# A change to a kernel

A Trainium2 kernel in raw Bass. Each change is traced through the code before it is run; then its result is given, and at the end why.

## The inputs

From the reference program:

~~~python
D_MODEL = 2048
BATCH = 1
SEQ = 256
DEPTH = 1
CTX_LEN = 256
GRID_W = 64
N_BRANCH = 4
BRANCH_W = D_MODEL // N_BRANCH
GROUP_W = 128
N_GROUPS = BRANCH_W // GROUP_W
N_IN_SLICES = 8
IN_W = N_IN_SLICES * BRANCH_W
POOL_WINDOWS = (2, 4, 8, 16)
CHUNK = 128
CONV_W = 4
LRU_C = 8.0
NA_HEADS = N_GROUPS
NA_HEAD_DIM = GROUP_W
NA_WIN_R = 8
NA_WIN_C = 16
D_FF = -(-(8 * D_MODEL) // (3 * 256)) * 256
EPS = 1e-6
NEG_INF = -1e30
kernel_name = "hybrid_pool_sgu_rglru_natten_gated_merge"
_drawn_inputs = setup_inputs
def setup_inputs(seed: int = 0) -> dict:
    key = jax.random.key(seed)
    ks = jax.random.split(key, 32)
    f32 = jnp.float32
    D = D_MODEL
    def nrm(k, shape, std):
        return jax.random.normal(k, shape, f32) * std
    a_c = jax.random.uniform(ks[21], (DEPTH, 2, BRANCH_W), f32, 0.9, 0.999)
    a_base = a_c ** (1.0 / LRU_C)
    return {
        "x": nrm(ks[0], (BATCH, SEQ, D), 1.0),
        "c": nrm(ks[1], (BATCH, D), 1.0),
        "ctx": nrm(ks[2], (BATCH, CTX_LEN, D), 1.0),
        "c_ctx": nrm(ks[3], (D,), 1.0),
        "w_mod": nrm(ks[4], (DEPTH, D, 6 * D), 0.5 * D ** -0.5),
        "b_mod": nrm(ks[5], (DEPTH, 6 * D), 0.02),
        "g_mix": 1.0 + nrm(ks[6], (DEPTH, D), 0.02),
        "g_ffn": 1.0 + nrm(ks[7], (DEPTH, D), 0.02),
        "g_final": 1.0 + nrm(ks[8], (D,), 0.02),
        "w_in": nrm(ks[9], (DEPTH, D, IN_W), D ** -0.5),
        "w_pool": nrm(ks[10], (DEPTH, N_GROUPS, GROUP_W, GROUP_W), GROUP_W ** -0.5),
        "pool_scale": 1.0 + nrm(ks[11], (DEPTH, BRANCH_W), 0.1),
        "gmlp_ln_g": 1.0 + nrm(ks[12], (DEPTH, BRANCH_W), 0.02),
        "w_sp": nrm(ks[13], (DEPTH, N_GROUPS, CHUNK, CHUNK), CHUNK ** -0.5),
        "b_sp": 1.0 + nrm(ks[14], (DEPTH, N_GROUPS, CHUNK), 0.1),
        "conv_w": nrm(ks[15], (DEPTH, CONV_W, BRANCH_W), CONV_W ** -0.5),
        "conv_b": nrm(ks[16], (DEPTH, BRANCH_W), 0.02),
        "w_rg": nrm(ks[17], (DEPTH, 2, N_GROUPS, GROUP_W, GROUP_W), GROUP_W ** -0.5),
        "b_rg": nrm(ks[18], (DEPTH, 2, BRANCH_W), 0.1),
        "w_ig": nrm(ks[19], (DEPTH, 2, N_GROUPS, GROUP_W, GROUP_W), GROUP_W ** -0.5),
        "b_ig": nrm(ks[20], (DEPTH, 2, BRANCH_W), 0.1),
        "lru_lam": jnp.log(a_base) - jnp.log1p(-a_base),
        "rpb": nrm(ks[22], (DEPTH, NA_HEADS, 2 * NA_WIN_R - 1, 2 * NA_WIN_C - 1), 0.1),
        "w_branch": nrm(ks[23], (DEPTH, N_BRANCH, BRANCH_W, D), BRANCH_W ** -0.5),
        "w_gate": nrm(ks[24], (DEPTH, D, N_BRANCH, D), D ** -0.5),
        "w_out": nrm(ks[25], (DEPTH, D, D), D ** -0.5),
        "w_ffn_gate": nrm(ks[26], (DEPTH, D, D_FF), D ** -0.5),
        "w_ffn_up": nrm(ks[27], (DEPTH, D, D_FF), D ** -0.5),
        "w_ffn_down": nrm(ks[28], (DEPTH, D_FF, D), D_FF ** -0.5),
    }
def setup_inputs(seed=0):
    import zlib
    import numpy as np
    out = dict(_drawn_inputs(seed))
    spreads = {}
    factors = {'g_mix': 5.79,
     'g_ffn': 33.597,
     'g_final': 23.021,
     'pool_scale': 14.576,
     'gmlp_ln_g': 67.16,
     'b_sp': 14.015,
     'b_rg': 23.971,
     'b_ig': 20.673,
     'rpb': 200.0,
     'conv_b': 10.387}
    for name, (base, spread) in spreads.items():
        noise = np.random.default_rng([zlib.crc32(name.encode()), seed]).standard_normal(out[name].shape)
        drawn = base * np.exp(spread * noise) if base else spread * noise
        out[name] = __import__('jax').numpy.asarray(drawn.astype(out[name].dtype))
    for name, factor in factors.items():
        out[name] = (out[name] * factor).astype(out[name].dtype)
    return out
~~~

## The kernel

This version passes the check below. Parts that the changes do not touch are left out, as marked.

~~~python
from contextlib import ExitStack
import numpy as np
import concourse.bass as bass
from concourse import mybir
F32 = mybir.dt.float32
F32R = mybir.dt.float32r
ALU = mybir.AluOpType
ACT = mybir.ActivationFunctionType
AX_X = mybir.AxisListType.X
P = 128
D = 2048
T = 256
KT = D // P
BW = 512
# ... lines 15 to 18 left out
RING = 4
PC = 2 * BW
GRID = 64
WIN_R, WIN_C = 8, 16
POOL_WINDOWS = (2, 4, 8, 16)
PAD = 8
ZW = T + 2 * PAD
CONV = 4
LW = T + CONV
EPS = 1e-6
# ... lines 29 to 36 stand in the diff
FFN0 = OUT0 + 4 * 8
LOOP0 = FFN0 + 16
LAST0 = LOOP0 + (FC - 1) * 24
# ... lines 40 to 48 stand in the diff
class Own:
    def __init__(self, eng, sem):
        self.eng, self.sem, self.n, self.i, self.per = eng, sem, 0, None, 0
    def did(self, ins):
        ins.then_inc(self.sem, 1)
        self.n += 1
        return ins
    def wait(self, back=0):
        n = self.n - back
        self.eng.wait_ge(self.sem, n if self.i is None else n + self.i * self.per)
# ... lines 59 to 65 left out
def build(nc, x, c, ctx, c_ctx, w_mod, b_mod, g_mix, g_ffn, g_final, w_in, w_pool, pool_scale,
# ... lines 67 to 69 left out
    with ctxs:
# ... lines 71 to 75 left out
        HI = sb("HI", [P, RING, PC], F32R)
        LO = sb("LO", [P, RING, PC], F32R)
        H = sb("H", [P, 2, KT, 2, T], F32R)
# ... lines 79 to 81 left out
        SC = sb("SC", [P, KT, 4], F32R)
        SCF = sb("SCF", [P, 2, KT])
        CST = sb("CST", [P, CST_N])
        IDENT = CST[:, 0:P]
        PA = sb("PA", [P, P])
        PB = sb("PB", [P, PB_N])
        MC1 = sb("MC1", [P, 2 * KT, 2])
        A1 = sb("A1", [P, KT, 2])
# ... lines 90 to 92 left out
        EPSC = sb("EPSC", [P, 1])
        ST = sb("ST", [P, 64])
        LRC = sb("LRC", [P, 8, 8])
        RSTD = sb("RSTD", [P, T])
        ATT = sb("ATT", [P, 8704])
        XT = ATT[:, 0:8192].rearrange("p (s k t) -> p s k t", s=2, k=KT)
        PAROW = ATT[:, 8192:8320]
        PBROW = ATT[0:PB_N, 8320:8448]
# ... lines 101 to 104 left out
        TB = ATT[:, 5120:6656].rearrange("p (h j n) -> p h j n", h=G4, j=6)
        PT = ATT[:, 6656:8704].rearrange("p (h j t) -> p h j t", h=2, j=4)
        S4 = ATT[:, 0:4096].rearrange("p (n e) -> p n e", n=NB)
        MG = ATT[:, 4096:8192].rearrange("p (f e) -> p f e", f=4)
        LT = ATT[:, 4096:8192].rearrange("p (u a e) -> p u a e", u=2, a=4)
        ACC = ATT[:, 0:4096].rearrange("p (n e) -> p n e", n=4)
        SG = ATT[:, 4096:5120]
        TG = ATT[:, 5120:6144]
# ... lines 113 to 119 stand in the diff
        U = BR[:, 3104:4128].rearrange("p (g t) -> p g t", g=G4)
        V = BR[:, 4128:5152].rearrange("p (s n) -> p s n", s=2)
        ZP = BR[:, 5152:6240].rearrange("p (g w) -> p g w", g=G4)
        Z = BR[:, 6240:7264].rearrange("p (b e) -> p b e", b=2)
        YF = BR[:, 7264:8288].rearrange("p (g t) -> p g t", g=G4)
        PR = BR[:, 6240:8288].rearrange("p (u e) -> p u e", u=4)
        SW = BR[:, 8288:11360].rearrange("p (m n) -> p m n", m=24)
        WSPT = BR[:, 11360:11872].rearrange("p (g n) -> p g n", g=G4)
# ... lines 128 to 133 left out
        MR = BR[:, 8192:10240].rearrange("p (s e) -> p s e", s=2)
# ... lines 135 to 137 left out
        ps = ctxs.enter_context(nc.psum_tensor("ps", [P, 8, BW], F32))
# ... lines 139 to 142 left out
        toeplitz = nc.dram_tensor("toeplitz_rows", [NB * NDR * GRID * PITCH], F32, kind="Internal").ap()
        landed = [sem(f"piece_landed{s}") for s in range(RING)]
        hi_done = sem("hi_done")
        lo_done = sem("lo_done")
        used = sem("piece_used")
        own_a, own_v = sem("act_own"), sem("dve_own")
        S = {}
        def s(name):
            if name not in S:
                S[name] = sem(name)
            return S[name]
        def view(w):
            return w.rearrange("(q t p) n -> p q t n", t=2, p=P)
        v_mod, v_in, v_out = view(w_mod[0]), view(w_in[0]), view(w_out[0])
        v_gate = w_gate[0].rearrange("(q t p) b n -> p q t (b n)", t=2, p=P)
        v_branch = w_branch[0].rearrange("b (q t p) n -> p (b q) t n", t=2, p=P)
        v_fg, v_fu, v_fd = view(w_ffn_gate[0]), view(w_ffn_up[0]), view(w_ffn_down[0])
        block = ctxs.enter_context(nc.Block())
        @block.sync
        def _(sp):
            def piece(p, j, view, q, col):
# ... lines 164 to 175 stand in the diff
                with sp.Fori(0, NB) as n:
                    for j in range(8):
                        piece(base + n * 8 + j, j, v_gate, j, n * D + f * BW)
            def branches(f, base):
                for j in range(8):
                    piece(base + 32 + j, j, v_branch, j, f * BW)
            with sp.Fori(0, 4) as f:
# ... lines 183 to 191 left out
            with sp.Fori(1, FC) as m:
# ... lines 193 to 195 left out
                for j in range(8):
                    sp.wait_ge(lo_done, base + 8 + j + 1)
                    sp.dma_start(RAW[:, j % RING, :].rearrange("p (t n) -> p t n", t=2),
                                 v_fd[:, bass.ds(m * 2 - 2 + j % 2, 1), :, j // 2 * BW:j // 2 * BW + BW])\
                        .then_inc(landed[j % RING], 16)
                for j in range(8):
                    piece(base + 16 + j, j, v_fu, j, m * BW)
            for j in range(8):
                piece(LAST0 + j, j, v_fd, 2 * FC - 2 + j % 2, j // 2 * BW)
            for t in range(2):
                sp.wait_ge(s("out_rows"), 4 * (t + 1))
                sp.dma_start(out[0, t * P:(t + 1) * P, :], OTOK[:, t, :]).then_inc(s(f"stored{t}"), 16)
            for t in range(2):
# ... lines 209 to 220 stand in the diff
                    (PBROW, PB_BR, b_rg[0].rearrange("k (a n) -> (k a) n", n=P)),
                    (PBROW, PB_BI, b_ig[0].rearrange("k (a n) -> (k a) n", n=P)),
                    (PBROW, PB_LAM, lru_lam[0].rearrange("k (a n) -> (k a) n", n=P)),
                    (PBROW, PB_GF, g_final.rearrange("(a n) -> a n", n=P))]
            for dst, r0, src in rows:
                n = src.shape[0]
                pool.dma_start(dst[r0:r0 + n, :], src).then_inc(s("rows_in"), 16)
# ... lines 228 to 232 left out
            pool.dma_start(toeplitz.rearrange("(r c m) -> r c m", r=NB * NDR, c=GRID),
                           RP.unsqueeze(1).to_broadcast([NB * NDR, GRID, PITCH])).then_inc(s("toeplitz_out"), 16)
            pool.wait_ge(s("h_free"), 1)
            for i, (m0, src) in enumerate(((0, w_pool[0]), (4, w_sp[0]), (8, w_rg[0].rearrange("a g p n -> (a g) p n")),
                                           (16, w_ig[0].rearrange("a g p n -> (a g) p n")))):
                n = src.shape[0]
                pool.dma_start(SW[:, m0:m0 + n, :], src.rearrange("m p n -> p m n")).then_inc(s("small_in"), 16)
            pool.dma_start(LNG, gmlp_ln_g.to_broadcast([P, BW])).then_inc(s("small_in"), 16)
            pool.dma_start(BSP, b_sp.rearrange("a g n -> a (g n)").to_broadcast([P, BW])).then_inc(s("small_in"), 16)
# ... lines 242 to 244 left out
            for half in range(2):
                for h in range(NB):
                    src = bass.AP(toeplitz.tensor, (h * NDR + 1 - half) * GRID * PITCH + GRID - 1,
                                  [[PITCH - 1, GRID], [GRID * PITCH, 6], [1, GRID]])
                    pool.dma_start(TB[half * GRID:(half + 1) * GRID, h, :, :], src).then_inc(s("tb_in"), 16)
            def mod_piece(r, j, m):
                pool.wait_ge(s("mod_used"), r + 1)
                pool.dma_start(MR[:, j % 2, :].rearrange("p (t n) -> p t n", t=2),
                               v_mod[:, j, :, bass.ds(2 * D + m * BW, BW)]).then_inc(s(f"mod_landed{j % 2}"), 16)
# ... lines 254 to 256 left out
            with pool.Fori(0, 16) as m:
                for j in range(8):
                    mod_piece(m * 8 + j, j, m)
        @block.scalar
        def _(act):
            own = Own(act, own_a)
            def high(base4, j):
                act.wait_ge(landed[j % RING], base4 * 16 + 16 * (j // 4 + 1))
# ... lines 265 to 294 stand in the diff
                if sl in (S_K, S_VAL, S_Q) and n < 2:
                    act.wait_ge(s("h_lo"), 8)
                if sl == S_K:
                    i = act.activation(KTT, ps[:, 0:4, :], ACT.Copy)
                elif sl == S_VAL:
                    i = act.activation(VAL, ps[:, 4:8, :], ACT.Copy)
                elif sl == S_Q:
                    i = act.activation(flat(ATT[:, 4096:5120]), pair(0), ACT.Copy, scale=float(P) ** -0.5)
# ... lines 303 to 317 left out
            def gate(f, n, b):
                act.wait_ge(used, f * BLK + (MIX0 + 8 * n + 8 + 4))
# ... lines 320 to 325 left out
                act.activation(flat(S4[:, n, :]), pair(b), ACT.Sigmoid).then_inc(s("gate_read"), 1)
            def straight(w):
# ... lines 328 to 333 left out
                if w == 63:
                    act.wait_ge(s("v_stats"), 1)
                    act.activation(ST[:, 32:34], ST[:, 28:32].rearrange("p (t e) -> p t e", e=2)[:, :, 1], ACT.Sqrt,
                                   bias=EPSC[:, 0:1]).then_inc(s("v_std"), 1)
                for half, w0 in enumerate((ATT_A, ATT_B)):
                    if w == w0 + 4:
                        for u in range(4):
                            act.wait_ge(s("row_max"), 4 * half + u + 1)
                            act.activation(PR[:, u, :], ps[:, 4 + u, :], ACT.Exp, bias=ST[:, 8 + u:9 + u],
                                           accum_out=ST[:, 12 + u:13 + u]).then_inc(s("exps"), 1)
# ... lines 344 to 355 left out
                if w == 76:
                    act.wait_ge(s("pool_mm"), 1)
                    for g in range(G4):
                        act.activation(Y[:, g, 0, :], ps[:, 4 + g // 2, g % 2 * T:g % 2 * T + T], ACT.Copy,
                                       scale=PB[:, PB_PS + g:PB_PS + g + 1]).then_inc(s("pool_hi"), 1)
                    act.wait_ge(s("sgu_float"), 1)
                    act.activation(Y[:, 4:8, 0, :], YF, ACT.Copy).then_inc(s("sgu_hi"), 1)
                if w == 70:
                    act.wait_ge(s("gelu_arg"), 1)
                    act.activation(S4[:, 3, :], S4[:, 3, :], ACT.Sigmoid, scale=2.0 * (2.0 / np.pi) ** 0.5).then_inc(s("gelu_sig"), 1)
                for g in range(G4):
                    if w == LRU_0 + LRU_STEP * g + 4:
                        for d in range(2):
# ... lines 369 to 375 left out
                            act.activation(LT[:, d, 0, :], ps[:, 4 + 2 * d, :], ACT.Sigmoid, bias=PB[:, PB_BR + col:PB_BR + col + 1]).then_inc(s("lru_r"), 1)
                            act.activation(LT[:, d, 1, :], ps[:, 5 + 2 * d, :], ACT.Sigmoid, bias=PB[:, PB_BI + col:PB_BI + col + 1]).then_inc(s("lru_i"), 1)
                        for d in range(2):
# ... lines 379 to 381 left out
                            act.activation(LT[:, d, 2, :], LT[:, d, 0, :], ACT.Tanh, scale=LRC[:, 6, col:col + 1]).then_inc(s("lru_t"), 1)
                            act.activation(LT[:, d, 3, :], LT[:, d, 0, :], ACT.Exp, scale=LRC[:, 7, col:col + 1]).then_inc(s("lru_e"), 1)
                        for d in range(2):
                            act.wait_ge(s("lru_w"), 2 * g + d + 1)
                            act.activation(LT[:, d, 3, :], LT[:, d, 3, :], ACT.Sqrt, scale=4.0).then_inc(s("lru_s"), 1)
                        act.wait_ge(s("lru_float"), g + 1)
# ... lines 388 to 394 stand in the diff
                for w in range(BLK):
                    high(f * (BLK // 4) + (MIX0 + w) // 4, w % 4)
                    if w in (11, 19, 27, 35):
                        n = (w - 11) // 8
                        gate(f, n, 2 * (n % 2))
            def merged_high(f):
                act.wait_ge(s("merge_add"), 4 * f + 4)
                act.wait_ge(used, MIX0 + 3 * BLK + 32 + 4)
# ... lines 403 to 406 left out
            for b in range(8):
                act.wait_ge(s("x_turned_again"), b + 1)
                act.activation(XM[:, b % 4 * 4:b % 4 * 4 + 4, b // 4 * P:b // 4 * P + P],
                               ps[:, 4 + b % 4, :].rearrange("p (k t) -> p k t", k=4), ACT.Copy).then_inc(s("xm_set"), 1)
            def square(n):
# ... lines 412 to 414 left out
                act.activation(SQ, XM[:, 4 * n:4 * n + 4, :], ACT.Square).then_inc(s("sq"), 1)
# ... lines 416 to 422 left out
            act.activation(RSTD[:, :], ps[:, 6, 0:T], ACT.Sqrt, bias=EPSC[:, 0:1], scale=1.0 / D).then_inc(s("rms2"), 1)
# ... lines 424 to 453 left out
            for n in range(4):
                act.wait_ge(s("xf_new"), n + 1)
                act.wait_ge(s("sq_used"), 4 + n)
                act.activation(SQ, XM[:, 4 * n:4 * n + 4, :], ACT.Square).then_inc(s("sqf"), 1)
            act.wait_ge(s("sq_used"), 8)
            act.activation(RSTD[:, :], ps[:, 6, 0:T], ACT.Sqrt, bias=EPSC[:, 0:1], scale=1.0 / D).then_inc(s("rms3"), 1)
            for b in range(8):
                act.wait_ge(s("y_turned"), b + 1)
                act.activation(OTOK[:, b // 4, b % 4 * BW:b % 4 * BW + BW], ps[:, b % 4, :], ACT.Copy).then_inc(s("out_rows"), 1)
        @block.vector
        def _(dve):
            own = Own(dve, own_v)
            tt, ts, stt = dve.tensor_tensor, dve.tensor_scalar, dve.scalar_tensor_tensor
            def low(p, j):
                dve.wait_ge(hi_done, p + 1)
                tt(LO[:, j % RING, :], RAW[:, j % RING, :], HI[:, j % RING, :], ALU.subtract).then_inc(lo_done, 1)
            dve.memset(EPSC[:, :], EPS).then_inc(lo_done, 1)
            dve.memset(ONES[:, :], 1.0).then_inc(lo_done, 1)
            dve.memset(ST[:, 48:49], 0.0).then_inc(lo_done, 1)
            dve.memset(ST[:, 49:50], 0.0).then_inc(lo_done, 1)
# ... lines 474 to 539 stand in the diff
            own.did(dve.memset(ZP[:, :, 0:PAD], 0.0))
            own.did(dve.memset(ZP[:, :, PAD + T:ZW], 0.0))
            def split_low(hi_sem, n, lo, src, hi_ap, done):
                dve.wait_ge(s(hi_sem), n)
                tt(lo, src, hi_ap, ALU.subtract).then_inc(s(done), 1)
            def straight(w):
                if w == 30:
                    dve.wait_ge(s("tb_in"), 16 * 8)
                    tt(TB.rearrange("p h j n -> p (h j) n"), TB.rearrange("p h j n -> p (h j) n"),
                       CST[:, CST_MASK:CST_MASK + GRID].unsqueeze(1).to_broadcast([P, 24, GRID]), ALU.add).then_inc(s("tb"), 1)
                for half, w0 in enumerate((ATT_A, ATT_B)):
                    if w == w0 + 4:
                        for u in range(4):
                            dve.wait_ge(s("scores"), 4 * half + u + 1)
                            dve.reduce_max(ST[:, 8 + u:9 + u], ps[:, 4 + u, :], AX_X, negate=True).then_inc(s("row_max"), 1)
                    if w == w0 + 6:
# ... lines 556 to 559 left out
                        for u in range(4):
                            ts(PR[:, u, :], PR[:, u, :], ST[:, 12 + u:13 + u], None, ALU.mult).then_inc(s("probs"), 1)
# ... lines 562 to 583 left out
                if w == 65:
# ... lines 585 to 588 left out
                    for g, win in enumerate(POOL_WINDOWS):
                        src, o, lo_, hi_ = ZP[:, g, :], 1, 1, ZW
# ... lines 591 to 632 left out
                for g in range(G4):
                    if w == LRU_0 + LRU_STEP * g + 4:
# ... lines 635 to 661 left out
                        own.did(tt(HS, LT[:, 0, 2, T:2 * T], LT[:, 1, 2, T:2 * T], ALU.add)); own.wait()
                        tt(HS, HS, LG[:, g * T:g * T + T], ALU.mult).then_inc(s("lru_float"), 1)
# ... lines 664 to 680 left out
            def merge(f, n, b):
                dve.wait_ge(used, f * BLK + (MIX0 + 34 + 2 * n + 4))
                dve.wait_ge(s("gate_read"), f * 4 + (n + 1))
                m = flat(MG[:, f, :]) if isinstance(f, int) else MG[:, bass.ds(f, 1), :].rearrange("p o (b e) -> p (o b) e", b=2)
                if n == 0:
                    tt(m, pair(b), flat(S4[:, n, :]), ALU.mult).then_inc(s("merge_read"), 1)
                    dve.wait_ge(s("merge_read"), f * 4 + (n + 1))
                    dve.memset(ST[:, 54:55], 0.0).then_inc(s("merge_add"), 1)
                else:
                    tt(flat(S4[:, n, :]), pair(b), flat(S4[:, n, :]), ALU.mult).then_inc(s("merge_read"), 1)
# ... lines 691 to 697 stand in the diff
                    merge(0, (w - 101) // 2, (w - 101) % 4)
            dve.wait_ge(s("lru_lo"), 4)
            dve.memset(ST[:, 55:56], 0.0).then_inc(s("mod_used"), 1)
            dve.memset(ST[:, 56:57], 0.0).then_inc(s("mod_used"), 1)
            dve.memset(ST[:, 57:58], 0.0).then_inc(s("branches_made"), 1)
            def mod_piece(r, j, land, acc, first):
                dve.wait_ge(s(f"mod_landed{j % 2}"), land)
                for t in range(2):
                    k = 2 * j + t
                    src, sc = MR[:, j % 2, t * BW:(t + 1) * BW], SCF[:, 0, k:k + 1]
# ... lines 708 to 713 left out
                dve.memset(ST[:, 58:59], 0.0).then_inc(s("mod_used"), 1)
# ... lines 715 to 718 left out
            with dve.Fori(1, 4) as f:
                own.enter(f, 1, 4 * 16 + 4)
                for w in range(BLK):
                    low(f * BLK + (MIX0 + w), w % 4)
                    if w < 32:
                        n, j = w // 8, w % 8
                        mod_piece(None, j, (f - 1) * 256 + (n * 64 + 16 * (j // 2 + 1)), ACCM[:, n % 2, :], j == 0)
                        if j == 7:
                            dve.memset(ST[:, 59:60], 0.0).then_inc(s("acc_made"), 1)
# ... lines 728 to 835 left out
            for n in range(4):
                down(FC - 1, n, LAST0 + 2 * n + 1)
                dve.wait_ge(s("down_read"), 4 * FC + n + 1)
                for k in range(4):
                    kk = 4 * n + k
# ... lines 841 to 850 left out
        def _(pe):
            mm = pe.matmul
            def turn(o, src, start=True):
                n = src.shape[0]
                return mm(o, src, IDENT[0:n, 0:n], start=start, stop=True, is_transpose=True, skip_group_check=True)
# ... lines 856 to 859 left out
            def ready(p):
                pe.wait_ge(lo_done, p + 1 + 4)
# ... lines 862 to 864 left out
            def piece(p, j, moving, outs, k0, first, last):
                ready(p)
                for t in range(2):
                    xh, xl = moving(k0 + t)
                    for f in range(4):
                        o, opens = outs(f)
                        i = rows3(o, *weights(j, t, f), xh, xl, first and t == 0 and opens, last and t == 1)
                i.then_inc(used, 1)
            def piece_rows(p, j, lhs, outs, k0, first, last):
# ... lines 874 to 881 left out
                i.then_inc(used, 1)
            def halves(b):
                return lambda f: (ps[:, b + f // 2, f % 2 * T:f % 2 * T + T], f % 2 == 0)
            def banks(b):
                return lambda f: (ps[:, b + f, :], True)
            def both(k):
                return H[:, :, k, 0, :], H[:, :, k, 1, :]
            def only_x(k):
                return HX[:, k, 0, :], HX[:, k, 1, :]
            def turned_tokens(k, q):
# ... lines 892 to 930 stand in the diff
                    for g in range(G4):
                        i = turn(ps[:, 2, g * P:g * P + P], SW[:, 4 + g, :], start=g == 0)
                    i.then_inc(s("wsp_turned"), 1)
                for half, w0 in enumerate((ATT_A, ATT_B)):
                    if w == w0:
                        pe.wait_ge(s("win_read"), 4)
# ... lines 937 to 940 left out
                        for u in range(4):
# ... lines 942 to 944 left out
                            mm(o[:, T:2 * T], IDENT, TB[:, h, 2 - 2 * t:6 - 2 * t, :], start=False, stop=True,
                               skip_group_check=True).then_inc(s("scores"), 1)
# ... lines 947 to 974 left out
                for g in range(G4):
                    if w == LRU_0 + LRU_STEP * g:
                        pe.wait_ge(s("conv"), g + 1)
                        pe.wait_ge(s("pool_lo"), 4)
                        pe.wait_ge(s("sgu_float"), 1)
                        if g:
                            pe.wait_ge(s("lru_i"), 2 * g)
                        for d in range(2):
                            mm(ps[:, 4 + 2 * d, :], SW[:, 8 + 4 * d + g, :], Z[:, g % 2, :], start=True, stop=True)
                            mm(ps[:, 5 + 2 * d, :], SW[:, 16 + 4 * d + g, :], Z[:, g % 2, :], start=True, stop=True)\
# ... lines 985 to 1001 stand in the diff
                        piece_rows(p, j, lambda k, q: turned_tokens(k, 2 + q), [ps[:, 2 + q, :] for q in range(2)], k0, first, last)
                    else:
                        piece(p, j, only_x, halves(2 if sl == S_LG else 0), k0, first, last)
                    straight(8 * n + j)
                    if sl == S_LRU and j == 7:
                        mm(ps[:, 3, 0:2], IDENT, CST[:, 0:2], start=True, stop=True, skip_group_check=True).then_inc(s("h_last_read"), 1)
# ... lines 1008 to 1030 left out
            def mod_sum(n):
                for k in range(4):
                    i = mm(ps[:, 4 + n % 2, k:k + 1], ACCM[:, n % 2, k * P:(k + 1) * P], ONES[:, 0:1], start=k == 0, stop=True,
                           skip_group_check=True)
# ... lines 1035 to 1056 left out
            for b in range(8):
                if b >= 4:
                    pe.wait_ge(s("xm_set"), b - 3)
                for k in range(4):
                    kk = b % 4 * 4 + k
                    i = turn(ps[:, 4 + b % 4, k * P:k * P + P], XT2[:, b // 4, kk * P:kk * P + P], start=k == 0)
                i.then_inc(s("x_turned_again"), 1)
            def sum_squares(n, name, count, first, last):
                pe.wait_ge(s(name), count)
                for k in range(4):
                    i = mm(ps[:, 6, 0:T], ONES[:, :], SQ[:, k * T:k * T + T], start=first and k == 0, stop=last and k == 3,
                           skip_group_check=True)
# ... lines 1069 to 1107 left out
            for k in range(KT):
                i = mm(ps[:, 0, k:k + 1], ACCG[:, k // 4, k % 4 * P:k % 4 * P + P], ONES[:, 0:1], start=k == 0, stop=True,
                       skip_group_check=True)
# ... lines 1111 to 1129 left out
_INS = ['x', 'c', 'ctx', 'c_ctx', 'w_mod', 'b_mod', 'g_mix', 'g_ffn', 'g_final', 'w_in', 'w_pool', 'pool_scale',
        'gmlp_ln_g', 'w_sp', 'b_sp', 'conv_w', 'conv_b', 'w_rg', 'b_rg', 'w_ig', 'b_ig', 'lru_lam', 'rpb',
        'w_branch', 'w_gate', 'w_out', 'w_ffn_gate', 'w_ffn_up', 'w_ffn_down']
def shape_constants():
    cst = np.zeros((P, CST_N), np.float32)
    cst[:, 0:P] = np.eye(P)
    col = np.arange(GRID)
# ... lines 1137 to 1143 stand in the diff
def kernel(**inputs):
    import concourse.bacc as _bacc
    from concourse.bass_utils import run_bass_kernel_spmd as _run
    nc = _bacc.Bacc("TRN2", target_bir_lowering=False, num_devices=1)
    arrays, args = {}, []
    cst, rc = shape_constants()
    for name, a in [(n, inputs[n]) for n in _INS] + [("cst", cst), ("rc", rc)]:
        a = np.ascontiguousarray(a)
        arrays[f"in_{name}"] = a
        args.append(nc.dram_tensor(f"in_{name}", a.shape, mybir.dt.from_np(a.dtype), kind="ExternalInput").ap())
    args.append(nc.dram_tensor("out_0", (1, T, D), F32, kind="ExternalOutput").ap())
# ... lines 1155 to 1157 left out
~~~

## The check

Each version is built for the chip and then run in the instruction-level simulator with its race detector on. The run must end, and the outputs must be finite and agree with the reference within bounds. A version can fail by a data race, a semaphore race, a deadlock, NaN or inf, wrong values, a read of memory that it has not written, or a refusal by the build. The simulator fills memory that was never written with NaN and refuses most reads of bytes that still belong to an earlier tile.

## Change 1, to the kernel above

~~~diff
--- before.py
+++ after.py
@@ -29,8 +29,15 @@
 MASKED = -1e30
 NDR = 7
 PITCH = 128
-MOD0 = 0
-WIN0 = MOD0 + 8 * 8
+START, _p = [], 0
+for _kind, _q in (("mod", 0), ("mod", 1), ("keys", 0), ("mod", 2), ("keys", 1), ("mod", 3), ("keys", 2), ("keys", 3)):
+    START.append((_kind, _q, _p, 16 if _kind == "mod" else 2))
+    _p += START[-1][3]
+STARTED = _p
+MOD_TURN = [26] + [p + 19 for kind, q, p, _ in START if kind == "mod" and 0 < q < 3] + [STARTED - 4]
+def after_turn(q, steps):
+    return STARTED - 1 if q == 3 else MOD_TURN[q] + steps
+WIN0 = STARTED - 8
 MIX0 = WIN0 + 8 * 8
 BLK = NB * 8 + NB * 2
 OUT0 = MIX0 + 4 * BLK
@@ -40,9 +47,9 @@
 S_POOL, S_U, S_V, S_LRU, S_LG, S_Q, S_K, S_VAL = range(8)
 WIN_ORDER = (S_K, S_VAL, S_Q, S_LRU, S_POOL, S_V, S_U, S_LG)
 PA_BMOD, PA_GMIX, PA_GFFN = 0, 96, 112
-PB_C, PB_CC, PB_PS, PB_CW, PB_CB, PB_BR, PB_BI, PB_LAM, PB_GF = 0, 16, 32, 36, 52, 56, 64, 72, 80
-PB_N = 96
-CST_MASK, CST_SEL, CST_N = 128, 192, 194
+PB_PS, PB_CW, PB_CB, PB_BR, PB_BI, PB_LAM, PB_GF = 0, 4, 20, 24, 32, 40, 48
+PB_N = 64
+CST_MASK, CST_N = 128, 192
 ATT_A, ATT_B = 36, 54
 LRU_STEP = 5
 LRU_0 = 77
@@ -113,7 +120,8 @@
         HD = ATT[:, 6144:7168]
         BR = sb("BR", [P, 13152])
         XTOK = BR[:, 0:8192].rearrange("p (s n) -> p s n", s=4)
-        MROW = BR[0:4, 8192:12288]
+        MROW = BR[0:4, 8192:9216]
+        CROW = BR[0:2 * KT, 12288:12416]
         LP = BR[:, 0:2080].rearrange("p (g s w) -> p g s w", g=G4, s=2)
         LG = BR[:, 2080:3104]
         RC = BR[:, 2080:3104].rearrange("p (g t) -> p g t", g=G4)
@@ -164,12 +172,22 @@
                 sp.wait_ge(lo_done, p + 1)
                 sp.dma_start(RAW[:, j % RING, :].rearrange("p (t n) -> p t n", t=2),
                              view[:, q, :, bass.ds(col, BW)]).then_inc(landed[j % RING], 16)
-            for k, src in enumerate((ctx[0, 0:P, :], ctx[0, P:T, :], x[0, 0:P, :], x[0, P:T, :])):
-                sp.dma_start(XTOK[:, k, :], src).then_inc(s(f"tokens{k}"), 16)
-            with sp.Fori(0, 8) as n:
-                for j in range(8):
-                    piece(n * 8 + j, j, v_mod, j, n * BW)
+            sp.dma_start(CROW[0:KT, :], c[0].rearrange("(a n) -> a n", n=P)).then_inc(s("crow_in"), 16)
+            sp.dma_start(CROW[KT:2 * KT, :], c_ctx.rearrange("(a n) -> a n", n=P)).then_inc(s("crow_in"), 16)
+            sp.dma_start(CST[:, :], cst).then_inc(s("cst_in"), 16)
+            tokens = (ctx[0, 0:P, :], ctx[0, P:T, :], x[0, 0:P, :], x[0, P:T, :])
+            for kind, q, p0, count in START:
+                for j in range(count):
+                    if kind == "mod":
+                        piece(p0 + j, p0 + j, v_mod, j % 8, j // 8 * D + q * BW)
+                    else:
+                        piece(p0 + j, p0 + j, v_in, 2 * q + j, S_K * BW)
+                    if p0 + j in (3, 5, 7, 9):
+                        k = (p0 + j - 3) // 2
+                        sp.dma_start(XTOK[:, k, :], tokens[k]).then_inc(s(f"tokens{k}"), 16)
             for n, sl in enumerate(WIN_ORDER):
+                if n == 0:
+                    continue
                 for j in range(8):
                     piece(WIN0 + 8 * n + j, j, v_in, j, sl * BW)
             def gates(f, base):
@@ -209,12 +227,9 @@
                 sp.wait_ge(s(f"stored{t}"), 16)
         @block.gpsimd
         def _(pool):
-            pool.dma_start(CST[:, :], cst).then_inc(s("cst_in"), 16)
             rows = [(PAROW, 0, b_mod[0].rearrange("(a n) -> a n", n=P)),
                     (PAROW, PA_GMIX, g_mix[0].rearrange("(a n) -> a n", n=P)),
                     (PAROW, PA_GFFN, g_ffn[0].rearrange("(a n) -> a n", n=P)),
-                    (PBROW, PB_C, c[0].rearrange("(a n) -> a n", n=P)),
-                    (PBROW, PB_CC, c_ctx.rearrange("(a n) -> a n", n=P)),
                     (PBROW, PB_PS, pool_scale[0].rearrange("(a n) -> a n", n=P)),
                     (PBROW, PB_CW, conv_w[0].rearrange("k (a n) -> (k a) n", n=P)),
                     (PBROW, PB_CB, conv_b[0].rearrange("(a n) -> a n", n=P)),
@@ -265,30 +280,47 @@
                 act.wait_ge(used, base4 * 4 + j + 1)
                 act.activation(HI[:, j % RING, :], RAW[:, j % RING, :], ACT.Copy).then_inc(hi_done, 1)
             act.wait_ge(s("consts_set"), 1)
-            for k in range(4):
-                act.wait_ge(s(f"tokens{k}"), 16)
-                act.activation(ATT[:, k * D:(k + 1) * D], XTOK[:, k, :], ACT.Square, accum_out=ST[:, k:k + 1])\
-                    .then_inc(s("ssq"), 1)
-            act.wait_ge(s("ssq"), 4)
-            act.activation(ST[:, 4:8], ST[:, 0:4], ACT.Sqrt, bias=EPSC[:, 0:1], scale=1.0 / D).then_inc(s("rms"), 1)
-            act.wait_ge(s("params"), 1)
-            act.activation(LRC[:, 0, :], PB[:, PB_LAM:PB_LAM + 8], ACT.Abs).then_inc(own_a, 1)
-            act.activation(ST[:, 16:48], PB[:, PB_C:PB_C + 32], ACT.Sigmoid).then_inc(s("sigc"), 1)
-            own.n = 1
-            own.wait()
-            act.activation(LRC[:, 1, :], LRC[:, 0, :], ACT.Exp, scale=-1.0).then_inc(s("explam"), 1)
+            act.wait_ge(s("c_turned"), 1)
+            act.activation(ST[:, 16:48], ps[:, 6, 0:2 * KT], ACT.Sigmoid).then_inc(s("sigc"), 1)
             act.wait_ge(s("siluc"), 1)
             act.activation(SC[:, :, 0:2], SCF[:, :, :].rearrange("p w k -> p k w"), ACT.Copy).then_inc(s("sc_hi"), 1)
-            for b in range(0, 16, 2):
-                act.wait_ge(s("x_turned"), b + 1)
-                act.activation(XT[:, b // 8, b % 4 * 4:b % 4 * 4 + 4, b // 4 % 2 * P:b // 4 % 2 * P + P],
-                               ps[:, b % 8, :].rearrange("p (k t) -> p k t", k=4), ACT.Copy).then_inc(s("xt_act"), 1)
-            with act.Fori(0, 8) as n:
-                for j in range(8):
-                    high(n * 2, j)
-            for q in range(8):
+            def input_high(q):
                 act.wait_ge(s("h_float"), q + 1)
                 act.activation(H[:, :, 2 * q:2 * q + 2, 0, :], XT[:, :, 2 * q:2 * q + 2, :], ACT.Copy).then_inc(s("h_hi"), 1)
+            def start(p):
+                if p in (7, 9, 11, 13):
+                    k = (p - 7) // 2
+                    act.wait_ge(s(f"tokens{k}"), 16)
+                    act.activation(ATT[:, k * D:(k + 1) * D], XTOK[:, k, :], ACT.Square, accum_out=ST[:, k:k + 1])\
+                        .then_inc(s("ssq"), 1)
+                if p == 13:
+                    act.wait_ge(s("ssq"), 4)
+                    act.activation(ST[:, 4:8], ST[:, 0:4], ACT.Sqrt, bias=EPSC[:, 0:1], scale=1.0 / D).then_inc(s("rms"), 1)
+                if 18 <= p < 26:
+                    b = 2 * (p - 18)
+                    act.wait_ge(s("x_turned"), b + 1)
+                    act.activation(XT[:, b // 8, b % 4 * 4:b % 4 * 4 + 4, b // 4 % 2 * P:b // 4 % 2 * P + P],
+                                   ps[:, 6, :].rearrange("p (k t) -> p k t", k=4), ACT.Copy).then_inc(s("xt_act"), 1)
+                if p == 43:
+                    act.wait_ge(s("params"), 1)
+                    own.did(act.activation(LRC[:, 0, :], PB[:, PB_LAM:PB_LAM + 8], ACT.Abs))
+                    own.wait()
+                    act.activation(LRC[:, 1, :], LRC[:, 0, :], ACT.Exp, scale=-1.0).then_inc(s("explam"), 1)
+                for kind, q, p0, _ in START:
+                    for part in range(2):
+                        if kind == "mod" and p == p0 + 8 * part + 11:
+                            act.wait_ge(used, p0 + 8 * part + 8 + 4)
+                            if q:
+                                act.wait_ge(s("mod1_turned"), q)
+                            act.activation(MROW[:, part * BW:(part + 1) * BW], ps[0:4, 4 + part, :], ACT.Copy)\
+                                .then_inc(s("mrow"), 1)
+                for q in range(4):
+                    for t in range(2):
+                        if p == after_turn(q, 3 + t):
+                            input_high(2 * q + t)
+            for p in range(STARTED):
+                high(p // 4, p % 4)
+                start(p)
             def evac_win(n):
                 act.wait_ge(used, WIN0 + 8 * n + 8 + 4)
                 sl = WIN_ORDER[n]
@@ -388,7 +420,7 @@
                         act.activation(Y[:, 8 + g, 0, :], HS, ACT.Copy).then_inc(s("lru_hi"), 1)
                 if w in (75, 83, 91, 99):
                     gate(0, (w - 75) // 8, 2 * ((w - 75) // 8 % 2))
-            for w in range(104):
+            for w in range(8, 104):
                 high((WIN0 + w) // 4, w % 4)
                 straight(w)
             with act.Fori(1, 4) as f:
@@ -474,66 +506,80 @@
             dve.memset(RP, 0.0).then_inc(s("rp_zero"), 1)
             dve.wait_ge(lo_done, 4)
             dve.memset(ST[:, 50:51], 0.0).then_inc(s("consts_set"), 1)
-            dve.wait_ge(s("params_turned"), 1)
-            own.did(dve.tensor_copy(PA[:, :], ps[:, 6, 0:P]))
-            own.did(dve.tensor_copy(PB[:, :], ps[:, 7, 0:PB_N]))
-            own.wait()
-            dve.memset(ST[:, 51:52], 0.0).then_inc(s("params"), 1)
             dve.wait_ge(s("sigc"), 1)
-            tt(SCF[:, :, :], PB[:, PB_C:PB_C + 32].rearrange("p (w k) -> p w k", w=2),
+            tt(SCF[:, :, :], ps[:, 6, 0:2 * KT].rearrange("p (w k) -> p w k", w=2),
                ST[:, 16:48].rearrange("p (w k) -> p w k", w=2), ALU.mult).then_inc(s("siluc"), 1)
             dve.wait_ge(s("siluc"), 1)
             dve.wait_ge(s("sc_hi"), 1)
             tt(SC[:, :, 2:4], SCF[:, :, :].rearrange("p w k -> p k w"), SC[:, :, 0:2], ALU.subtract).then_inc(s("sc_lo"), 1)
-            dve.wait_ge(s("rms"), 1)
-            own.did(dve.reciprocal(ST[:, 4:8], ST[:, 4:8]))
-            own.wait()
-            for k in range(4):
-                ts(XTOK[:, k, :], XTOK[:, k, :], ST[:, 4 + k:5 + k], None, ALU.mult).then_inc(s("rows_scaled"), 1)
-            dve.wait_ge(s("explam"), 1)
-            own.did(ts(LRC[:, 2, :], LRC[:, 1, :], 2.0, None, ALU.add)); own.wait()
-            own.did(dve.reciprocal(LRC[:, 2, :], LRC[:, 2, :])); own.wait()
-            own.did(tt(LRC[:, 2, :], LRC[:, 2, :], LRC[:, 1, :], ALU.mult)); own.wait()
-            own.did(tt(LRC[:, 3, :], LRC[:, 2, :], LRC[:, 2, :], ALU.mult)); own.wait()
-            own.did(ts(LRC[:, 4, :], LRC[:, 3, :], 1.0 / 17, 1.0 / 15, ALU.mult, ALU.add)); own.wait()
-            for d in (13, 11, 9, 7, 5, 3, 1):
-                own.did(tt(LRC[:, 4, :], LRC[:, 4, :], LRC[:, 3, :], ALU.mult)); own.wait()
-                own.did(ts(LRC[:, 4, :], LRC[:, 4, :], 1.0 / d, None, ALU.add)); own.wait()
-            own.did(stt(LRC[:, 4, :], LRC[:, 4, :], 2.0, LRC[:, 2, :], ALU.mult, ALU.mult)); own.wait()
-            own.did(ts(LRC[:, 5, :], PB[:, PB_LAM:PB_LAM + 8], -1.0, 0.0, ALU.mult, ALU.max)); own.wait()
-            own.did(tt(LRC[:, 5, :], LRC[:, 5, :], LRC[:, 4, :], ALU.add)); own.wait()
-            own.did(ts(LRC[:, 6, :], LRC[:, 5, :], 4.0, None, ALU.mult))
-            own.did(ts(LRC[:, 7, :], LRC[:, 5, :], -8.0, None, ALU.mult))
-            for b in range(1, 16, 2):
-                dve.wait_ge(s("x_turned"), b + 1)
-                dve.tensor_copy(XT[:, b // 8, b % 4 * 4:b % 4 * 4 + 4, b // 4 % 2 * P:b // 4 % 2 * P + P],
-                                ps[:, b % 8, :].rearrange("p (k t) -> p k t", k=4)).then_inc(s("xt_dve"), 1)
-            with dve.Fori(0, 8) as n:
-                for j in range(8):
-                    low(n * 8 + j, j)
-            dve.wait_ge(used, MOD0 + 64 + 4)
-            dve.tensor_copy(MROW.rearrange("p (b e) -> p b e", b=8), ps[0:4, :, :]).then_inc(s("mrow"), 1)
-            dve.wait_ge(s("mod1_turned"), 1)
-            own.did(tt(MC1[:, :, :], ps[:, 7, 0:64].rearrange("p (j w) -> p j w", w=2),
-                       PA[:, PA_BMOD:PA_BMOD + 32].unsqueeze(2).to_broadcast([P, 32, 2]), ALU.add))
-            own.wait()
-            own.did(stt(A1[:, :, :], MC1[:, KT:2 * KT, :], 1.0,
-                        PA[:, PA_GMIX:PA_GMIX + KT].unsqueeze(2).to_broadcast([P, KT, 2]), ALU.add, ALU.mult))
-            own.wait()
-            dve.wait_ge(s("xt_act"), 8)
-            dve.wait_ge(s("xt_dve"), 8)
-            def h_low(q):
-                dve.wait_ge(s("h_hi"), q + 1)
-                tt(H[:, :, 2 * q:2 * q + 2, 1, :], XT[:, :, 2 * q:2 * q + 2, :], H[:, :, 2 * q:2 * q + 2, 0, :],
-                   ALU.subtract).then_inc(s("h_lo"), 1)
-            for q in range(8):
+            def mod1_columns(q):
+                dve.wait_ge(s("mod1_turned"), q + 1)
+                rows = ps[:, 7, 0:32].rearrange("p (g k w) -> p g k w", g=2, w=4)
+                mc = MC1.rearrange("p (g k) w -> p g k w", g=2)[:, :, 4 * q:4 * q + 4, :]
+                bias = PA[:, PA_BMOD:PA_BMOD + 32].rearrange("p (g k) -> p g k", g=2)[:, :, 4 * q:4 * q + 4]
+                own.did(tt(mc, rows[:, :, :, 0:2], bias.unsqueeze(3).to_broadcast([P, 2, 4, 2]), ALU.add)); own.wait()
+                own.did(tt(mc, rows[:, :, :, 2:4], mc, ALU.add)); own.wait()
+                own.did(stt(A1[:, 4 * q:4 * q + 4, :], MC1[:, KT + 4 * q:KT + 4 * q + 4, :], 1.0,
+                            PA[:, PA_GMIX + 4 * q:PA_GMIX + 4 * q + 4].unsqueeze(2).to_broadcast([P, 4, 2]), ALU.add, ALU.mult))
+                own.wait()
+            def input_float(q):
+                if q == 0:
+                    dve.wait_ge(s("xt_act"), 8)
+                    dve.wait_ge(s("xt_dve"), 8)
                 for k in (2 * q, 2 * q + 1):
                     for side, w in ((0, 1), (1, 0)):
                         i = ts(XT[:, side, k, :], XT[:, side, k, :], A1[:, k, w:w + 1], MC1[:, k, w:w + 1], ALU.mult, ALU.add)
                 i.then_inc(s("h_float"), 1)
-                if q:
-                    h_low(q - 1)
-            h_low(7)
+            def input_low(q):
+                dve.wait_ge(s("h_hi"), q + 1)
+                tt(H[:, :, 2 * q:2 * q + 2, 1, :], XT[:, :, 2 * q:2 * q + 2, :], H[:, :, 2 * q:2 * q + 2, 0, :],
+                   ALU.subtract).then_inc(s("h_lo"), 1)
+            def start(p):
+                if p == 11:
+                    dve.wait_ge(s("params_turned"), 1)
+                    own.did(dve.tensor_copy(PA[:, :], ps[:, 6, 0:P]))
+                    own.did(dve.tensor_copy(PB[:, :], ps[:, 7, 0:PB_N]))
+                    own.wait()
+                    dve.memset(ST[:, 51:52], 0.0).then_inc(s("params"), 1)
+                if p == 14:
+                    dve.wait_ge(s("rms"), 1)
+                    own.did(dve.reciprocal(ST[:, 4:8], ST[:, 4:8]))
+                    own.wait()
+                if 14 <= p < 18:
+                    k = p - 14
+                    ts(XTOK[:, k, :], XTOK[:, k, :], ST[:, 4 + k:5 + k], None, ALU.mult).then_inc(s("rows_scaled"), 1)
+                if 18 <= p < 26:
+                    b = 2 * (p - 18) + 1
+                    dve.wait_ge(s("x_turned"), b + 1)
+                    dve.tensor_copy(XT[:, b // 8, b % 4 * 4:b % 4 * 4 + 4, b // 4 % 2 * P:b // 4 % 2 * P + P],
+                                    ps[:, 7, :].rearrange("p (k t) -> p k t", k=4)).then_inc(s("xt_dve"), 1)
+                if p == 46:
+                    dve.wait_ge(s("explam"), 1)
+                    own.did(ts(LRC[:, 2, :], LRC[:, 1, :], 2.0, None, ALU.add)); own.wait()
+                    own.did(dve.reciprocal(LRC[:, 2, :], LRC[:, 2, :])); own.wait()
+                    own.did(tt(LRC[:, 2, :], LRC[:, 2, :], LRC[:, 1, :], ALU.mult)); own.wait()
+                    own.did(tt(LRC[:, 3, :], LRC[:, 2, :], LRC[:, 2, :], ALU.mult)); own.wait()
+                    own.did(ts(LRC[:, 4, :], LRC[:, 3, :], 1.0 / 17, 1.0 / 15, ALU.mult, ALU.add)); own.wait()
+                    for d in (13, 11, 9, 7, 5, 3, 1):
+                        own.did(tt(LRC[:, 4, :], LRC[:, 4, :], LRC[:, 3, :], ALU.mult)); own.wait()
+                        own.did(ts(LRC[:, 4, :], LRC[:, 4, :], 1.0 / d, None, ALU.add)); own.wait()
+                    own.did(stt(LRC[:, 4, :], LRC[:, 4, :], 2.0, LRC[:, 2, :], ALU.mult, ALU.mult)); own.wait()
+                    own.did(ts(LRC[:, 5, :], PB[:, PB_LAM:PB_LAM + 8], -1.0, 0.0, ALU.mult, ALU.max)); own.wait()
+                    own.did(tt(LRC[:, 5, :], LRC[:, 5, :], LRC[:, 4, :], ALU.add)); own.wait()
+                    own.did(ts(LRC[:, 6, :], LRC[:, 5, :], 4.0, None, ALU.mult))
+                    own.did(ts(LRC[:, 7, :], LRC[:, 5, :], -8.0, None, ALU.mult))
+                for q in range(4):
+                    if p == after_turn(q, 1):
+                        mod1_columns(q)
+                    for t in range(2):
+                        if p == after_turn(q, 2 + t):
+                            input_float(2 * q + t)
+                    for t in range(2):
+                        if p == after_turn(q, 4 + t):
+                            input_low(2 * q + t)
+            for p in range(STARTED):
+                low(p, p)
+                start(p)
             dve.memset(ST[:, 52:53], 0.0).then_inc(s("h_free"), 1)
             own.did(dve.memset(LP[:, :, :, 0:2], 0.0))
             own.did(dve.memset(LP[:, :, :, 2 + T:LW], 0.0))
@@ -691,7 +737,7 @@
                     dve.wait_ge(s("merge_read"), f * 4 + (n + 1))
                     dve.wait_ge(s("merge_add"), f * 4 + n)
                     tt(m, m, flat(S4[:, n, :]), ALU.add).then_inc(s("merge_add"), 1)
-            for w in range(104):
+            for w in range(8, 104):
                 low(WIN0 + w, w % 4)
                 straight(w)
                 if w in (101, 103):
@@ -892,39 +938,55 @@
                 a = slice(q % 2 * P, q % 2 * P + P)
                 return H[:, q // 2, k, 0, a], H[:, q // 2, k, 1, a]
             pe.wait_ge(s("cst_in"), 16)
-            pe.wait_ge(s("rows_in"), 16 * 12)
-            turn(ps[:, 6, 0:P], PAROW).then_inc(used, 1)
-            turn(ps[:, 7, 0:PB_N], PBROW).then_inc(used, 1)
-            turn(ps[:, 0, 0:P], PAROW).then_inc(used, 1)
-            turn(ps[:, 1, 0:P], PAROW).then_inc(used, 1)
-            turn(ps[:, 2, 0:P], PAROW).then_inc(s("params_turned"), 1)
-            for b in range(16):
-                pe.wait_ge(s("rows_scaled"), b // 4 + 1)
-                if b in (6, 7):
-                    pe.wait_ge(s("params"), 1)
-                if b >= 8:
-                    pe.wait_ge(s("xt_dve" if b % 2 else "xt_act"), (b - 8) // 2 + 1)
-                for k in range(4):
-                    kk = b % 4 * 4 + k
-                    i = turn(ps[:, b % 8, k * P:k * P + P], XTOK[:, b // 4, kk * P:kk * P + P], start=k == 0)
-                i.then_inc(s("x_turned"), 1)
-            pe.wait_ge(s("sc_lo"), 1)
-            pe.wait_ge(s("xt_dve"), 8)
-            pe.wait_ge(s("xt_act"), 8)
-            for n in range(8):
-                o = ps[0:4, n, :]
-                for j in range(8):
-                    ready(n * 8 + j)
-                    for t in range(2):
-                        for w, part in enumerate((HI, LO)):
-                            i = mm(o, SC[:, 2 * j + t, :], part[:, j % RING, t * BW:(t + 1) * BW],
-                                   start=j + t + w == 0, stop=j + t + w == 9, skip_group_check=True)
-                    i.then_inc(used, 1)
-            pe.wait_ge(s("mrow"), 1)
-            for j in range(32):
-                i = mm(ps[:, 7, 2 * j:2 * j + 2], MROW[:, j * P:(j + 1) * P], CST[0:4, CST_SEL:CST_SEL + 2],
-                       start=j == 0, stop=True, skip_group_check=True)
-            i.then_inc(s("mod1_turned"), 1)
+            pe.wait_ge(s("crow_in"), 32)
+            turn(ps[:, 6, 0:2 * KT], CROW).then_inc(s("c_turned"), 1)
+            for b in range(4):
+                turn(ps[:, b, 0:P], IDENT).then_inc(used, 1)
+            def start(p):
+                if p == 9:
+                    pe.wait_ge(s("rows_in"), 16 * 10)
+                    pe.wait_ge(s("siluc"), 1)
+                    turn(ps[:, 6, 0:P], PAROW)
+                    turn(ps[:, 7, 0:PB_N], PBROW).then_inc(s("params_turned"), 1)
+                if 16 <= p < 24:
+                    i = p - 16
+                    for b in (2 * i, 2 * i + 1):
+                        pe.wait_ge(s("rows_scaled"), b // 4 + 1)
+                        if i == 0:
+                            pe.wait_ge(s("params"), 1)
+                        else:
+                            pe.wait_ge(s("xt_dve" if b % 2 else "xt_act"), i)
+                        for k in range(4):
+                            kk = b % 4 * 4 + k
+                            m = turn(ps[:, 6 + b % 2, k * P:k * P + P], XTOK[:, b // 4, kk * P:kk * P + P], start=k == 0)
+                        m.then_inc(s("x_turned"), 1)
+                if p in MOD_TURN:
+                    q = MOD_TURN.index(p)
+                    pe.wait_ge(s("mrow"), 2 * q + 2)
+                    pe.wait_ge(s("xt_dve"), 8)
+                    if q:
+                        pe.wait_ge(s("h_float"), 2 * q - 1)
+                    for k in range(8):
+                        m = turn(ps[:, 7, 4 * k:4 * k + 4], MROW[:, k * P:(k + 1) * P], start=k == 0)
+                    m.then_inc(s("mod1_turned"), 1)
+            for kind, q, p0, count in START:
+                for j in range(count):
+                    p = p0 + j
+                    if kind == "mod":
+                        if q == 0 and j == 0:
+                            pe.wait_ge(s("sc_lo"), 1)
+                        if q and j % 8 == 0:
+                            pe.wait_ge(s("mrow"), 2 * q - 1 + j // 8)
+                        ready(p)
+                        for t in range(2):
+                            for w, part in enumerate((HI, LO)):
+                                i = mm(ps[0:4, 4 + j // 8, :], SC[:, 2 * (j % 8) + t, :], part[:, p % RING, t * BW:(t + 1) * BW],
+                                       start=j % 8 + t + w == 0, stop=j % 8 + t + w == 9, skip_group_check=True)
+                        i.then_inc(used, 1)
+                    else:
+                        pe.wait_ge(s("h_lo"), 2 * q + j + 1)
+                        piece(p, p, both, banks(0), 4 * q + 2 * j, q + j == 0, q + j == 4)
+                    start(p)
             def straight(w):
                 if w == 18:
                     pe.wait_ge(s("small_in"), 16 * 7)
@@ -985,17 +1047,19 @@
                                 .then_inc(s("lru_mm"), 1)
             win_wait = {2: 1, 3: 2, 4: 3, 5: 1, 6: 5, 7: 6}
             for n, sl in enumerate(WIN_ORDER):
+                if n == 0:
+                    continue
+                if n == 1:
+                    pe.wait_ge(s("mrow"), 8)
                 if n in win_wait:
                     pe.wait_ge(s("win_read"), win_wait[n])
                 if n == 5:
                     pe.wait_ge(s("wspt"), 1)
                 for j in range(8):
                     p = WIN0 + 8 * n + j
-                    if n == 0:
-                        pe.wait_ge(s("h_lo"), j + 1)
                     k0, first, last = 2 * j, j == 0, j == 7
-                    if sl in (S_K, S_LRU):
-                        piece(p, j, both, banks(0 if sl == S_K else 4), k0, first, last)
+                    if sl == S_LRU:
+                        piece(p, j, both, banks(4), k0, first, last)
                     elif sl == S_VAL:
                         piece_rows(p, j, turned_tokens, [ps[:, 4 + q, :] for q in range(4)], k0, first, last)
                     elif sl == S_V:
@@ -1137,7 +1201,6 @@
     start = np.clip(col - WIN_C // 2, 0, GRID - WIN_C)
     ok = (col[None, :] >= start[:, None]) & (col[None, :] < start[:, None] + WIN_C)
     cst[:, CST_MASK:CST_MASK + GRID] = np.tile(np.where(ok, 0.0, MASKED), (2, 1))
-    cst[0:4, CST_SEL:CST_SEL + 2] = [[1, 0], [0, 1], [1, 0], [0, 1]]
     t = np.arange(T)
     rc = [1.0 / (np.clip(t + w // 2, 0, T) - np.clip(t - w // 2, 0, T)) for w in POOL_WINDOWS]
     return cst, np.concatenate(rc).astype(np.float32)
~~~

### Trace

**Step 1. The hunks.**
- Constants: `START`, `MOD_TURN`, `after_turn`; `WIN0 = STARTED - 8`.
- `PB_C`, `PB_CC` and `CST_SEL` go; `PB_N` is 64, `CST_N` is 192.
- `MROW` shrinks to BR 8192:9216; `CROW` is new at BR 12288:12416, 32 partitions.
- SP: loads CROW and CST, interleaves modulation pieces, key pieces and tokens, and skips window slice 0.
- Pool: loses the CST load and two row loads.
- ACT: sigmoid from bank 6, then 72 pieces with `start(p)`; the window loop runs from 8.
- DVE: per-quarter `mod1_columns`, `input_float` and `input_low` inside its own `start(p)`; the window loop runs from 8.
- PE: CROW turn, dummy turns, modulation in banks 4 and 5, keys in banks 0 to 3, token turns in 6 and 7, column turns in 7.
- `shape_constants`: the SEL rows go.

**Step 2. Numbering.** mod0 is 0–15, mod1 16–31, keys0 32–33, mod2 34–49, keys1 50–51, mod3 52–67, keys2 68–69, keys3 70–71. `STARTED` = 72, so `WIN0` = 64 and `MIX0` = 128, as before. `MOD_TURN` = [26, 35, 53, 68]. Window pieces resume at `WIN0 + 8` = 72, so the count is continuous.

**Step 3. Ring counts.** `high(p // 4, p % 4)` waits landed[p%4] ≥ 16·(p//4+1) and `used` ≥ p+1. Four dummy turns seed `used`, so p=4 needs piece 0 consumed and p=71 needs piece 67. SP's `lo_done` ≥ p+1, with four seed memsets, frees RAW the same way. One transfer per slot is in flight, which meets the DMA page's warning about shared semaphores in the Trainium skill. When PE is inside piece P, ACT can therefore reach `start(P+3)`; inside PE `start(p)`, ACT can reach `start(p+4)`.

**Step 4. The c path.** PE waits `cst_in` 16 and `crow_in` 32, both full counts. CROW [32,128] turns into ps[:,6,0:32]: columns 0:16 are c, 16:32 c_ctx, the old PB order. ACT takes the sigmoid, DVE waits `sigc` before its bank 6 read, and PE waits `siluc` before turning PAROW into bank 6 at p=9. PE waits `sc_lo` before the first modulation matmul. Does CROW collide with RP, which DVE memsets early? RP's definition is left out; the printed lines show no overlap. LNG and BSP load only after `h_free`.

**Step 5. Parameters.** Rows left: 3 for PAROW and 7 for PBROW, so `16 * 10` matches. Offsets 0,4,20,24,32,40,48 with lengths 4,16,4,8,8,8,16 end at 64 = `PB_N`. DVE reads banks 6 and 7 at step 11 after `params_turned`; PE's first token turn at p=16 waits `params`.

**Step 6. Tokens.** SP issues token k after pieces 3,5,7,9; ACT needs them at 7,9,11,13. `rms` at 13 leads DVE's reciprocal and scaling at 14–17. PE at p=16+i needs `rows_scaled` b//4+1: p=16 needs 1, p=22 needs 4. For i=1, PE in `start(17)` waits `xt_act` 1, made by ACT `start(18)`, and `xt_dve` 1, made by DVE step 18. Both wait only on turns of `start(16)`. i=7 waits counts of 7, made at step 24, reachable from `start(23)`. The eighth bank 7 read is covered by `xt_dve` 8 at p=26.

**Step 7. MROW and banks 4, 5.** ACT evacuates at 11,19; 27,35; 45,53; 63,71. Step 27 waits `used` ≥ 28 (pieces through 23) and `mod1_turned` ≥ 1, which PE makes in `start(26)`. PE p=16 waits `mrow` 1 before rewriting bank 4; p=24 waits 2 before bank 5; p=34 waits 3; p=52 waits 5; p=60 waits 6. Every bank reader precedes its next writer. PE `start(35)` needs `mrow` 4 from ACT `start(35)`, which needs `used` 36, pieces through 31: already met.

**Step 8. Does the tail deadlock?** PE `start(68)` waits `mrow` 8. ACT reaches it in `start(71)`; `high(71)` needs piece 67 and the evacuation needs `used` 72, also piece 67. PE then turns, giving `mod1_turned` 4, consumes piece 69 on `h_lo` 6 (DVE step 58), and stops at piece 70 for `h_lo` 7. DVE at step 71 runs columns(3), float 6, float 7, low 6, low 7. ACT, after its copy in the same step, runs high 6 and 7. Nothing there needs piece 70, since `low(71)` needs only `high(71)`. It drains.

**Step 9. Earlier quarters.** q=0: columns at 27, floats 28,29, highs 29,30, lows 30,31; keys at 32 and 33 need `h_lo` 1 and 2. q=1: 36, 37–38, lows 39,40; keys at 50. q=2: lows 57,58; keys at 68. Is bank 7 rewritten under DVE's read? `h_float` ≥ 2q−1 is 1, 3, 5; each comes after `mod1_columns(q-1)` and its `own.wait()`. Closed.

**Step 10. Arithmetic.** Parts at columns q·512 and D+q·512 give shift and scale; blocks k 0–3 and 4–7 match `g=2, k=4`. Rows 0,1 are the hi parts of c and c_ctx, rows 2,3 the lo parts, so adding 0:2, bias and 2:4 replaces SEL. Each instruction has one PSUM input, as the PSUM page demands. Three free dimensions already appear in the H subtraction. A1 reads columns 4q..4q+3, exactly those floats 2q and 2q+1 use. The turns set `start` only for k=0, and later columns have clear bits, so they overwrite. The keys open at q+j=0 and close only at (3,1); k0 = 4q+2j runs 0..14, and nothing else writes banks 0–3 between. Modulation stops at j=7, t=1, w=1.

**Step 11. `MC1.rearrange`.** The other printed lines slice a tensor from `sb` before rearranging it; this one calls it on whatever `sb` returns, and `sb` is left out. Whether that object has the method is not visible. The shape split itself is valid.

**Step 12. The handover.** `h_free` follows `input_low(7)`, which follows the last MROW read through `mod1_turned` 4, so SW may overwrite MROW. S_VAL writes banks 4–7: `mrow` 8 covers 4 and 5; `h_lo` 8 at piece 71 covers DVE's bank 7 read and, through `xt_act` 8 in `input_float(0)`, bank 6. Printed `straight` actions all have w ≥ 18; the lines of ACT's slice-0 evacuation are left out, and its wait is `used` ≥ 76, pieces through 71. LRC work at 43 and 46 waits `params` and `explam`; `own.did` keeps the count 1.

**Step 13. Weighing.** No printed line yields a cycle, an unordered access or a wrong index. The riskiest new access is the turn into bank 7 and MROW's reuse, closed by `pe.wait_ge(s("h_float"), 2 * q - 1)` and `act.wait_ge(s("mod1_turned"), q)`. Residual doubt lies in the unseen RP placement and the bare `MC1.rearrange`. The forecast is a pass.

Verdict before the run: it passes the check (chance of passing: 81 in 100).

### Result

The version passed the check.

## Why change 1 passed

A near version read memory that it had not written, or went out of bounds:

~~~text
RuntimeError: Attempt to read data for sbuf tensor A1 (id: 16) accessed memory that's uninitialized
~~~

From that version to this one:

~~~diff
--- before.py
+++ after.py
@@ -36,4 +36,6 @@
 STARTED = _p
 MOD_TURN = [26] + [p + 19 for kind, q, p, _ in START if kind == "mod" and 0 < q < 3] + [STARTED - 4]
+def after_turn(q, steps):
+    return STARTED - 1 if q == 3 else MOD_TURN[q] + steps
 WIN0 = STARTED - 8
 MIX0 = WIN0 + 8 * 8
@@ -313,7 +315,7 @@
                             act.activation(MROW[:, part * BW:(part + 1) * BW], ps[0:4, 4 + part, :], ACT.Copy)\
                                 .then_inc(s("mrow"), 1)
-                for q, turned in enumerate(MOD_TURN):
+                for q in range(4):
                     for t in range(2):
-                        if p == min(turned + 3 + t, STARTED - 1):
+                        if p == after_turn(q, 3 + t):
                             input_high(2 * q + t)
             for p in range(STARTED):
@@ -567,12 +569,12 @@
                     own.did(ts(LRC[:, 6, :], LRC[:, 5, :], 4.0, None, ALU.mult))
                     own.did(ts(LRC[:, 7, :], LRC[:, 5, :], -8.0, None, ALU.mult))
-                for q, turned in enumerate(MOD_TURN):
-                    if p == min(turned + 1, STARTED - 1) and q < 3 or p == STARTED - 1 and q == 3:
+                for q in range(4):
+                    if p == after_turn(q, 1):
                         mod1_columns(q)
                     for t in range(2):
-                        if p == min(turned + 2 + t, STARTED - 1):
+                        if p == after_turn(q, 2 + t):
                             input_float(2 * q + t)
                     for t in range(2):
-                        if p == min(turned + 4 + t, STARTED - 1):
+                        if p == after_turn(q, 4 + t):
                             input_low(2 * q + t)
             for p in range(STARTED):
~~~

The place most easily broken is the last modulation quarter. `MOD_TURN` is [26, 35, 53, 68], while the startup loop ends at step 71 (`STARTED` is 72). Adding 1 to 5 steps to 68 runs past the end, so the work has to be folded back without changing its order.

The near version folded each action with `min`, but sent `mod1_columns(3)` to `p == STARTED - 1`, step 71. `input_float(6)` fell at min(68 + 2, 71) = 70. That call scales k = 12 and 13 by `A1[:, k, w:w + 1]`, and only `mod1_columns(3)` writes A1 columns 12 to 15. VectorE therefore read them one step too early, which is the message's uninitialized read of A1. For q = 0 to 2 the offsets never reach 71 and the order was already right.

`return STARTED - 1 if q == 3 else MOD_TURN[q] + steps` puts all of q = 3 at step 71. There the loop body's order decides: columns, floats 6 and 7, lows 6 and 7. `own.wait()` after the A1 write orders the read behind it. The rule comes from the check, which refuses reads of unwritten memory, and from the code's order. What a chip would do with the near version is not run.

The trace in hindsight. Steps 8 and 10 decided it together: step 8 gives the order "columns(3), float 6, float 7, low 6, low 7" at step 71, and step 10 matches A1 columns 4q..4q+3 to the floats that use them. Step 9 gives the same order for q = 0 and 1, and for q = 2 only the lows. Step 13 ranked bank 7 and MROW reuse as riskiest, whereas the near version broke on A1. Three steps rested on left-out lines: step 4 (RP's placement), step 11 (what `sb` returns) and step 12 (where ACT calls the slice-0 evacuation; its wait and its copy to `KTT` are printed in `evac_win`). The result settles, for build and simulator, that `MC1.rearrange` is accepted and that RP's placement caused no reported fault.

To carry over. When staged work is folded into the last step of an unrolled loop, list each stage's step number for the final group and check that the writer of each operand still comes before its reader on that engine.
